# A change to a kernel

A Trainium2 kernel in raw Bass for eight cores. Each change is traced through the code before it is run; then its result is given, and at the end why.

## The inputs

From the reference program:

~~~python
D_MODEL = 1024
BATCH = 8
SEQ = 4096
DEPTH = 2
N_EVEN = (DEPTH + 1) // 2
N_ODD = DEPTH // 2
D_A = D_MODEL // 2
CONV_WIDTH = 31
CONV_PAD = CONV_WIDTH // 2
N_POOL = 4
POOL_WINDOWS = (2, 4, 8, 16)
D_B = D_MODEL // 2
G_POOL = D_B // N_POOL
N_FOURIER = 4
D_C = D_MODEL // 2
H_C = D_C // N_FOURIER
N_SGU = 4
D_D = D_MODEL // 2
H_D = D_D // N_SGU
CHUNK = 128
D_IN_EVEN = 2 * D_A + D_B
D_IN_ODD = D_C + 2 * D_D
D_MIX = D_A + D_B
D_FF = ((8 * D_MODEL // 3 + 255) // 256) * 256
EPS = 1e-6
kernel_name = "hybrid_conv_pool_fourier_sgu_encoder"
def setup_inputs(seed: int = 0) -> dict:
    key = jax.random.key(seed)
    ks = jax.random.split(key, 24)
    f32 = jnp.float32
    nrm = lambda k, shape, scale: jax.random.normal(k, shape, f32) * scale
    return {
        'x': jax.random.normal(ks[0], (BATCH, SEQ, D_MODEL), f32),
        'mix_norm_g': 1.0 + nrm(ks[1], (DEPTH, D_MODEL), 0.02),
        'ffn_norm_g': 1.0 + nrm(ks[2], (DEPTH, D_MODEL), 0.02),
        'ev_w_in': nrm(ks[3], (N_EVEN, D_MODEL, D_IN_EVEN), D_MODEL ** -0.5),
        'ev_conv_w': nrm(ks[4], (N_EVEN, CONV_WIDTH, D_A), CONV_WIDTH ** -0.5),
        'ev_conv_b': nrm(ks[5], (N_EVEN, D_A), 0.02),
        'ev_ln_g': 1.0 + nrm(ks[6], (N_EVEN, D_A), 0.02),
        'ev_ln_b': nrm(ks[7], (N_EVEN, D_A), 0.02),
        'ev_pool_w': nrm(ks[8], (N_EVEN, N_POOL, G_POOL, G_POOL), G_POOL ** -0.5),
        'ev_pool_scale': 1.0 + nrm(ks[9], (N_EVEN, N_POOL, G_POOL), 0.02),
        'ev_w_out': nrm(ks[10], (N_EVEN, D_MIX, D_MODEL), D_MIX ** -0.5),
        'od_w_in': nrm(ks[11], (N_ODD, D_MODEL, D_IN_ODD), D_MODEL ** -0.5),
        'od_fourier_w': nrm(ks[12], (N_ODD, N_FOURIER, H_C, H_C), H_C ** -0.5),
        'od_v_ln_g': 1.0 + nrm(ks[13], (N_ODD, N_SGU, H_D), 0.02),
        'od_v_ln_b': nrm(ks[14], (N_ODD, N_SGU, H_D), 0.02),
        'od_spatial_w': nrm(ks[15], (N_ODD, N_SGU, CHUNK, CHUNK), CHUNK ** -0.5),
        'od_spatial_b': 1.0 + nrm(ks[16], (N_ODD, N_SGU, CHUNK), 0.02),
        'od_w_out': nrm(ks[17], (N_ODD, D_MIX, D_MODEL), D_MIX ** -0.5),
        'ffn_w_gate': nrm(ks[18], (DEPTH, D_MODEL, D_FF), D_MODEL ** -0.5),
        'ffn_w_up': nrm(ks[19], (DEPTH, D_MODEL, D_FF), D_MODEL ** -0.5),
        'ffn_w_down': nrm(ks[20], (DEPTH, D_FF, D_MODEL), D_FF ** -0.5),
        'final_norm_g': 1.0 + nrm(ks[21], (D_MODEL,), 0.02),
    }
~~~

## The kernel

This version passes the check below. Parts that the changes do not touch are left out, as marked.

~~~python
import numpy as np
from contextlib import ExitStack
import concourse.bass as bass
import concourse.mybir as mybir
from concourse.bass_utils import run_bass_kernel_spmd
F32 = mybir.dt.float32
BF16 = mybir.dt.bfloat16
AF = mybir.ActivationFunctionType
ALU = mybir.AluOpType
S = 4096
D = 1024
DFF = 2816
# ... lines 13 to 15 left out
HJ = NJ // 2
# ... lines 17 to 19 left out
PH = 8
NB = S // PH
NG = 32
WINS = (2, 4, 8, 16)
PW = 261
ORDER = (3, 0, 1, 2)
# ... lines 26 to 39 left out
UP_OF = [GL.index((1, jp)) for up, jp in GL]
SUM_GU = [(3, 5, 2, ALU.add), (4, 3, 0, ALU.subtract), (5, 0, 5, ALU.subtract), (6, 1, 4, ALU.subtract)]
SUM_DN = [(3, 5, 0, ALU.subtract), (4, 2, 3, ALU.subtract), (5, 2, 5, ALU.subtract), (6, 1, 4, ALU.subtract)]
SUM_G = [(3, 5, 2, ALU.add), (4, 3, 0, ALU.subtract), (5, 0, 5, ALU.subtract), (6, 1, 4, ALU.subtract)]
SUM_H = [(3, 5, 0), (4, 2, 3), (5, 2, 5), (6, 1, 4)]
AHEAD = (1, 2)
PIECES = [[("d", up, d, kh) for d in range(nd) for up in range(2) for kh in range(2)] + [("w", j) for j in range(HJ)]
          for nd in AHEAD]
O_G, O_HT, O_SLOT, O_X = 0, 78848, 107520, 150528
O_XIN, O_HB, O_GBC, O_MISC = 183296, 195584, 199680, 207872
# ... lines 50 to 52 left out
O_XO0 = ([74752 + i * 4096 for i in range(6)] + [47424 + i * 4096 for i in range(4)] + [63808, 67904] +
         [i * 4096 for i in range(4)])
# ... lines 55 to 61 stand in the diff
for _s in range(NST):
    STREAM += [("d", up, d) for d in range(5) for up in range(2)] + [("s", 0), ("s", 1)]
    STREAM += [("w", PRD[p][1]) for p in DOWN]
AT = [(n + 2) % NSL for n in range(len(STREAM))]
AT[3:9] = [NSL, NSL + 1, 2, 0, NSL, 1]
BEFORE = [max([m for m in range(n) if AT[m] == AT[n]], default=-1) for n in range(len(STREAM))]
def item_of(st, g):
    return 19 * st + (g // 2 if g < 20 else g - 10)
def stream_places():
    at, nxt = {}, 5
    def more(place, done):
        nonlocal nxt
        at[place] = []
# ... lines 75 to 110 left out
class Event:
    def __init__(self, sem, step, value):
        self.sem, self.step, self.value, self.n = sem, step, value, 0
    def up(self, key):
# ... lines 115 to 120 stand in the diff
    def wait_ge(self, event, key):
        v = event.value[key] if self.counted else event.value.get(key, 0)
        if v > self.seen.get(id(event), 0):
            self.seen[id(event)] = v
            self.apart()
            self.held = event.sem, v
    def apart(self):
        if self.held is not None:
            self.eng.wait_ge(*self.held)
            self.held = None
    def carrying(self, operation):
        def issue(*args, **kw):
            held, self.held = self.held, None
            op = operation(*args, **kw)
            if held is not None:
                op._wait_ge(*held)
            return op
        return issue
# ... lines 139 to 143 left out
def make_consts():
# ... lines 145 to 149 left out
    edge = np.ones((4, 2, PH), dtype=np.float32)
# ... lines 151 to 165 left out
    sp = (32 * a[None, :] + b[:, None])
# ... lines 167 to 173 left out
IN_SHAPES = {
# ... lines 175 to 187 left out
    "gcs": [128, 2, 32, 128], "cs128": [128, 2, 128],
}
class Events:
    def __init__(self, es, nc, values):
        def event(name, step=1):
            return Event(es.enter_context(nc.semaphore(name)), step, values.setdefault(name, {}))
        def dma(name, n=None):
            return event(name, 16) if n is None else [event(name + str(i), 16) for i in range(n)]
        self.gain = dma("gain", 2)
# ... lines 197 to 199 left out
        self.pconsts = dma("pconsts")
        self.w_in = dma("w_in", 4)
# ... lines 202 to 207 stand in the diff
        self.y_in = self.c_in = dma("mixed_in", 4)
        self.xo = dma("xo", 10)
        self.xo_out = dma("xo_out", 16)
        self.slot = dma("slot", 5)
# ... lines 212 to 221 stand in the diff
        self.cv = event("cv")
        self.cs = event("cs")
# ... lines 224 to 233 left out
        self.sig = event("sig")
        self.pq = event("pq")
# ... lines 236 to 257 left out
        self.ln = event("ln")
# ... lines 259 to 270 left out
        self.fill = event("fill")
# ... lines 272 to 274 left out
        self.piece_p = event("piece_p")
# ... lines 276 to 279 left out
class Bufs:
    def __init__(self, nc, ps):
        base = (nc.sbuf_base + 31) // 32 * 32
        count = [0]
        def at(name, off, shape, dt):
            count[0] += 1
            return nc.alloc_sbuf_tensor_at("sb%d_%s" % (count[0], name), shape, dt, offset=base + off)
        end = [O_MISC]
        def misc(name, shape, dt):
            off = end[0]
            n = int(np.prod(shape[1:])) * (4 if dt is F32 else 2)
            end[0] += (n + 31) // 32 * 32
            return at(name, off, shape, dt)
        self.ps = ps
        self.ident = misc("ident", [128, 128], BF16)
        self.sel = misc("sel", [128, 128], BF16)
        self.pw = misc("pw", [128, 4, 128], BF16)
        self.evp = misc("evp", [128, NG, 3], F32)
        self.pscale = misc("pscale", [128, 4], F32)
        self.mask = misc("mask", [128, 16], F32)
        self.mhalf = misc("mhalf", [128, 4], F32)
        self.ss = misc("ss", [128, 8], F32)
        self.rs = misc("rs", [128, 8], F32)
        self.fss = misc("fss", [128, 8], F32)
        self.frs = misc("frs", [128, 8], F32)
# ... lines 305 to 310 stand in the diff
        self.hb3 = [at("hb", o, [128, D], BF16) for o in HB3]
        self.junk = at("junk", JUNK, [128, D], BF16)
        self.w_in0 = at("w_in0", 100544, [128, 8, 1536], BF16)
        self.hT0 = [at("hT", 125120 + i * 8192, [128, 8, 512], BF16) for i in range(2)]
        self.yTp = [at("yTp", o, [128, 4, PH, 256], BF16) for o in (0, 30720)]
        self.piece0 = [at("prep", 16384 + i * 7168, [128, 7, 512], BF16)[:] for i in range(2)]
        self.convv = at("convv", 47424, [128, NG * 5 * PH], F32)
        self.CW = [at("CW", o + i * 1280, [128, 5, 128], BF16)
                   for o, n in ((52544, 8), (141504, 6), (183296, 18)) for i in range(n)]
# ... lines 320 to 327 stand in the diff
        self.w_lo = at("w_lo", 62784, [128, 4, D], BF16)
        stt = at("stt", 66496, [128, 2 * NB], F32)
        self.stt = [[stt[:, 2 * b0 + i * n:2 * b0 + (i + 1) * n] for i in range(2)] for b0, n in zip(BLK0, BLKN)]
        t1 = at("t1", 70592, [128, 2, 2, BLKN[1]], F32)
        self.t1 = [at("t1", o, [128, 2, BLKN[1]], F32) for o in (100544, 102624, 104704)] + [t1[:, 0], t1[:, 1]]
        self.yTc = [at("yTc", o, [128, 4, PH, 256], BF16) for o in (123904, 150528)]
# ... lines 334 to 350 left out
        self.vln = at("vln", 111616, [128, 2, 512], F32)
        self.gcs = at("gcs", 115712, [128, 2, 32, 128], BF16)
# ... lines 353 to 358 left out
        self.A = [at("A", 78848 + i * 8192, [128, 32, 128], BF16) for i in range(2)]
# ... lines 360 to 374 left out
    def piece(self, l, k):
        if l == 0:
            return self.piece0[k % 2]
        return self.G[:, :, (10, 9, 8)[k % 4 % 3], :] if k < 12 else self.piece1[k % 2]
# ... lines 379 to 391 left out
def piece_buf(l, k):
    return k % 2 if l == 0 or k >= 12 else k % 4 % 3
def fourier_move(B, k, what, h, x):
    ps, b = B.ps, k % 8
# ... lines 396 to 402 left out
def sp_program(nc, counted, T, B, E):
    sp = Line(nc.sync, counted)
    dma = sp.behind(nc.sync.dma_start)
    x, xres, out = T["x"], T["xres"], T["out"]
    cdr, udr, ydr, gud, gus, wds = T["cdr"], T["udr"], T["ydr"], T["gud"], T["gus"], T["wds"]
# ... lines 408 to 431 left out
        dma(out=B.xin[k][:], in_=src).then_inc(*E.xin[k].up((n, pos)))
    def piece_store(l, k):
        it, buf, b = PIECES[l][k], B.piece(l, k), piece_buf(l, k)
        if it[0] == "w":
            dst = wds[l].rearrange("s p n -> p s n")[:, :, it[1] * 512:(it[1] + 1) * 512]
        else:
            dst = gud[l, it[1], it[2], it[3]].rearrange("p (s n) -> p s n", n=512)
        if l == 1 and k < 12:
            sp.wait_ge(E.piece_p, (l, k, 3))
        else:
            sp.wait_ge(E.piece_v, (l, k, 3))
        dma(out=dst, in_=buf).then_inc(*E.piece_out[b].up((l, k)))
    def xo_ld(l, t):
        k = XO[l][t]
# ... lines 446 to 452 stand in the diff
                sp.wait_ge(E.cv, (1, (1, 2, 5, 7)[t - 6]))
            if t == 23:
                sp.wait_ge(E.op, (0, 15))
            held = [n for n in range(t) if XO0[n] == k]
            if held:
                sp.wait_ge(E.xo_out[k], (0, held[-1]))
        else:
            src = nat(xres, t)
            if t == 0:
                sp.wait_ge(E.fp, ("a", 3, 28))
            if t >= 8:
                sp.wait_ge(E.xo_out[k], (1, t - 8))
            st = ORDER.index(t // 8)
            for i in (range(8) if st == 0 else (t % 8,)):
                sp.wait_ge(E.x_out[i], (0, st, i))
        dma(out=B.xo[l][k][:], in_=src).then_inc(*E.xo[t % 10].up((l, t)))
# ... lines 469 to 471 left out
        dma(out=perm(xres, t) if l == 0 else nat(xres, t), in_=B.xo[l][k][:]).then_inc(*E.xo_out[k].up((l, t)))
# ... lines 473 to 478 left out
    def u_load(tg):
# ... lines 480 to 482 left out
        sp.wait_ge(E.fill, "U")
# ... lines 484 to 486 left out
    dma(out=B.gain[0][:], in_=T["norm_g"][0]).then_inc(*E.gain[0].up(0))
# ... lines 488 to 490 left out
    for T_ in range(9):
        for j in range(4):
# ... lines 493 to 499 left out
            if u == 2:
                for o, i in ((B.convv, "ev_conv_v"), (B.mask, "mask"), (B.evp, "ev_vec"), (B.pscale, "ev_pscale"),
                             (B.edge, "edge")):
                    dma(out=o[:], in_=T[i]).then_inc(*E.consts.up(0))
# ... lines 504 to 522 left out
    def ln_step(hf, i):
        b0, v0, n = BLK0[hf], VO[hf], BLKN[hf]
        if 5 <= i < 18 and i % 4 == 1:
            c = (i - 5) // 4
            sp.wait_ge(E.silu_y, (hf, 8 * c + 7))
            for p in range(PH):
                dma(out=ydr.rearrange("(g h) p b -> p h g b", h=16)[p, :, 8 * c:8 * c + 8, b0:b0 + n],
# ... lines 530 to 536 left out
    for i in range(2 * NG + 2):
        if i == 8:
            piece_store(0, s)
            s += 1
# ... lines 541 to 548 stand in the diff
    dma(out=B.gain[0][:], in_=T["norm_g"][1]).then_inc(*E.gain[0].up(1))
    def slot_free(l, n):
        a, before = AT[n], BEFORE[n]
        if before < 0:
            if n == 0 and l == 0:
                sp.wait_ge(E.op, (0, 15))
            elif n == 0:
                sp.wait_ge(E.piece_out[1], (1, 17))
# ... lines 557 to 560 left out
        st, k = divmod(before, 19)
        if k < 12:
            sp.wait_ge(E.gu, (l, st, "P3", 2 * k + 1 if k < 10 else k + 10))
            if made_inline(l, before):
                sp.wait_ge(E.sum_out[a], (l, before))
        else:
            sp.wait_ge(E.dn, (l, st, DOWN[k - 12], 3))
    def load(l, n):
        a, it = AT[n], STREAM[n]
# ... lines 570 to 572 left out
        if it[0] == "d":
            v = B.weights(a)
            if it[2] < AHEAD[l]:
                if n < 4:
                    for h in range(2):
                        k = PIECES[l].index(("d", it[1], it[2], h))
                        sp.wait_ge(E.piece_out[piece_buf(l, k)], (l, k))
            else:
                m = STREAM.index(it)
                sp.wait_ge(E.sum_out[AT[m]], (l, m))
            for h in range(2):
                dma(out=v[:, h], in_=gud[l, it[1], it[2], h].rearrange("p (s n) -> p s n", n=512)
                    ).then_inc(*E.slot[a].up((l, n)))
        elif it[0] == "s":
            m = STREAM.index(it)
            sp.wait_ge(E.sum_out[AT[m]], (l, m))
            dma(out=B.single(a), in_=gus[l, it[1]]).then_inc(*E.slot[a].up((l, n)))
# ... lines 590 to 599 stand in the diff
            if t >= 3 and t + FAR[l] < NT:
                xo_ld(l, t + FAR[l])
# ... lines 602 to 610 stand in the diff
        load(l, 1)
        for n in (2, 3, 4):
            load(l, n)
    def ffn(l):
        nn = 2 * l + 1
        def sum_store(n):
            a, it = AT[n], STREAM[n]
            sp.wait_ge(E.wsum, (l, n))
            if it[0] == "s":
                dma(out=gus[l, it[1]], in_=B.single(a)).then_inc(*E.sum_out[a].up((l, n)))
            else:
                v = B.weights(a)
                for h in range(2):
                    dma(out=gud[l, it[1], it[2], h].rearrange("p (s n) -> p s n", n=512), in_=v[:, h]
# ... lines 625 to 631 left out
        def x_store(st, i):
            if l == 0:
                dst = group_rows(0, st, i)
                sp.wait_ge(E.acc, (l, st, "P3", i) if i < 4 else (l, st, "P4", i - 4))
            else:
                dst = nat(out, ORDER[st] * 8 + i)
# ... lines 638 to 649 left out
        for st in range(NST):
            for g in range(NJ + 1):
# ... lines 652 to 667 left out
                elif l == 0:
                    if g == 9:
                        sp.wait_ge(E.hb, (1, 31))
                        dma(out=B.gain[0][:], in_=T["norm_g"][2]).then_inc(*E.gain[0].up(2))
# ... lines 672 to 696 left out
        dma(out=cdr[t * 128:(t + 1) * 128, :], in_=B.cst[t % 4][:]).then_inc(*E.c_out[t % 4].up(("c", t)))
    def c_load(q):
# ... lines 699 to 701 left out
        if q == 0:
            for i in range(8):
# ... lines 704 to 710 stand in the diff
            u = 4 * T_ + j
# ... lines 712 to 721 left out
            if w % 4 == 2 and w > 2 and s < len(PIECES[1]):
                piece_store(1, s)
# ... lines 724 to 727 left out
    dma(out=B.gain[0][:], in_=T["norm_g"][3]).then_inc(*E.gain[0].up(3))
    sp.wait_ge(E.tr, (2, 31))
    dma(out=B.gain[1][:], in_=T["norm_g"][4]).then_inc(*E.gain[1].up(4))
# ... lines 731 to 735 left out
def pool_program(nc, counted, T, B, E):
    pool = Line(nc.gpsimd, counted)
    memset, dma = pool.behind(nc.gpsimd.memset), pool.behind(nc.gpsimd.dma_start)
    tensor_tensor, tensor_scalar = pool.carrying(nc.gpsimd.tensor_tensor), pool.carrying(nc.gpsimd.tensor_scalar)
    def root(n, pos):
# ... lines 741 to 746 left out
        tensor_scalar(out=B.rs[:, c], in0=B.ss[:, c], scalar1=float(EPS), scalar2=None, op0=ALU.add
# ... lines 748 to 750 left out
    def piece_load(l, k):
        it, buf, b = PIECES[l][k], B.piece(l, k), piece_buf(l, k)
        if k in (12, 13) and l == 1:
            pool.wait_ge(E.dn, (0, 3, "P4", 3))
        elif l == 1 and k < 12:
            st = 1 + k // 4
# ... lines 757 to 763 stand in the diff
            w = T["ffn_w_down"][l]
            r0, r1 = it[1] * 128, (it[1] + HJ) * 128
            pairs = [(buf[:, 0], w[r0:r0 + 128, 0:512]), (buf[:, 5], w[r0:r0 + 128, 512:1024]),
                     (buf[:, 1], w[r1:r1 + 128, 0:512]), (buf[:, 2], w[r1:r1 + 128, 512:1024])]
        else:
            pairs = raw_gu(T, l, it, buf)
        for o, i in pairs:
            dma(out=o, in_=i).then_inc(*E.piece[b].up((l, k)))
    def piece_sums(l, k):
        buf, b = B.piece(l, k), piece_buf(l, k)
        seq = SUM_DN if PIECES[l][k][0] == "w" else SUM_GU
        pool.wait_ge(E.piece[b], (l, k))
        for i, (o, x, y, op) in enumerate(seq):
            if i:
                pool.wait_ge(E.piece_p, (l, k, i - 1))
            tensor_tensor(out=buf[:, o], in0=buf[:, x], in1=buf[:, y], op=op).then_inc(*E.piece_p.up((l, k, i)))
    def load_inline(l, n):
        a, it = AT[n], STREAM[n]
        before = BEFORE[n]
        if before >= 0:
            pool.wait_ge(E.gu, (l, 0, "P3", 2 * before + 1))
            if made_inline(l, before):
                pool.wait_ge(E.sum_out[a], (l, before))
        elif l == 0:
            pool.wait_ge(E.op, (0, 31))
            if n in (3, 4):
# ... lines 790 to 796 stand in the diff
        if it[0] == "s":
            pairs = raw_gu(T, l, it, B.single(a).rearrange("p (s n) -> p s n", n=512))
        else:
            v = B.weights(a)
            pairs = raw_gu(T, l, it + (0,), v[:, 0]) + raw_gu(T, l, it + (1,), v[:, 1])
        for o, i in pairs:
            dma(out=o, in_=i).then_inc(*E.raw[a].up((l, n)))
    dma(out=B.ident[:], in_=T["ident"]).then_inc(*E.ident.up(0))
    memset(B.mhalf[:], -0.5).then_inc(*E.fill.up("mhalf"))
    memset(B.ones[:], 1.0).then_inc(*E.fill.up("ones"))
    wv = T["ev_w_in"].rearrange("(k p) n -> p k n", p=128)
    for kk in (0, 2, 4, 6):
        dma(out=B.w_in0[:, kk:kk + 2, 0:1024], in_=wv[:, kk:kk + 2, 0:1024]).then_inc(*E.w_in[0].up(0))
    pool.wait_ge(E.fill, "mhalf")
    root(0, 0)
    root(0, 1)
    dma(out=B.w_in0[:, :, 1024:1536], in_=wv[:, :, 1024:1536]).then_inc(*E.w_in[1].up(0))
    root(0, 2)
# ... lines 815 to 823 stand in the diff
        g = cwn
        if g >= NG:
            return
        cwn += 1
        if g == 0:
            pool.wait_ge(E.consts, 0)
# ... lines 830 to 836 stand in the diff
    s = 0
    for T_ in range(9):
        for j in range(4):
# ... lines 840 to 842 left out
            if u == 2:
                for o, i in ((B.sel, "sel"), (B.pw, "ev_pool_w"), (B.sbrow, "od_spatial_b")):
                    dma(out=o[:], in_=T[i]).then_inc(*E.pconsts.up(0))
            if u >= 4 and u % 3 == 1 and T_ < 8:
                piece_load(0, s)
# ... lines 848 to 851 left out
                build_cw()
# ... lines 853 to 872 stand in the diff
        for n in (2, 3, 4):
            if made_inline(l, n):
                load_inline(l, n)
    def ffn(l):
        nn = 2 * l + 1
        def final_root(st, i):
            c = slice(i, i + 1)
# ... lines 880 to 882 left out
            tensor_scalar(out=B.frs[:, c], in0=B.fss[:, c], scalar1=float(EPS), scalar2=None, op0=ALU.add
# ... lines 884 to 926 left out
    w1 = T["od_w_in"].rearrange("(k p) n -> p k n", p=128)
    run_out(0)
    ffn(0)
    def v_root(t):
# ... lines 931 to 934 left out
        tensor_scalar(out=B.vrs[:, k, :], in0=B.mv[:, t % 4, :, 1], scalar1=float(EPS), scalar2=None, op0=ALU.add
                      ).then_inc(*E.veps.up(t))
        pool.wait_ge(E.veps, t)
        tensor_tensor(out=B.vrs[:, k, :], in0=B.vrs[:, k, :], in1=B.mhalf[:], op=ALU.pow).then_inc(*E.vrs.up(t))
# ... lines 939 to 945 stand in the diff
        if t >= 6:
            pool.wait_ge(E.sgu, t - 6)
        tensor_tensor(out=vn[:], in0=vt[:], in1=B.vln[:, 1, :], op=ALU.add).then_inc(*E.vn.up(t))
    pool.wait_ge(E.dn, (0, 3, "P4", 3))
    dma(out=B.swT[:], in_=T["od_spatial_wT"]).then_inc(*E.sw.up(0))
# ... lines 951 to 957 stand in the diff
            u = 4 * T_ + j
# ... lines 959 to 965 left out
            if w % 4 == 0 and s < len(PIECES[1]):
                piece_load(1, s)
                s += 1
    pool.wait_ge(E.proj, ("v", 31))
    dma(out=B.w_out1[:], in_=T["od_w_out"].rearrange("(k p) n -> p k n", p=128)).then_inc(*E.w_out[2].up(0))
    run_out(1)
    ffn(1)
def pe_program(nc, counted, B, E):
    pe = Line(nc.tensor, counted)
    ps, mm = B.ps, pe.carrying(nc.tensor.matmul)
# ... lines 976 to 988 left out
    def ag(tg, c):
        k = 4 * tg + c
        b0 = (0, 2, 4)[k % 3]
# ... lines 992 to 1016 left out
    for T_ in range(9):
# ... lines 1018 to 1033 left out
    def conv(hf, g):
        b = cv_bank()
        n, b0 = BLKN[hf], BLK0[hf]
# ... lines 1037 to 1077 left out
    def lhs0(n):
        q, p = divmod(n, PH)
        hf, i = divmod(q, 2)
        bs = slice(i * 128, (i + 1) * 128)
        return [B.yTc[hf][:, c, p, bs] for c in range(4)] + [B.yTp[hf][:, g, p, bs] for g in range(4)]
    def lhs1(t):
        ts = slice(t * 128, (t + 1) * 128)
        return [B.yTf[h][:, ts] for h in range(4)] + [B.yTv[:, g, ts] for g in range(4)]
    def out_proj(l, t):
        b = (0, 2, 4)[t % 3]
        lhs, w = (lhs0(t), B.w_out0) if l == 0 else (lhs1(t), B.w_out1)
        if l == 0 and t in (0, 8):
            for c in range(4):
                pe.wait_ge(E.y_in[c], t // 8)
# ... lines 1092 to 1098 stand in the diff
                pe.wait_ge(*f_out(key))
        if t >= 3:
# ... lines 1101 to 1116 left out
    def ffn(l):
# ... lines 1118 to 1157 left out
        for st in range(NST):
            for g in range(NJ + 1):
                m = g - 1
                if g < NJ:
                    A, Bb, C = g % 2, 2 + g % 2, 4 + g % 2
# ... lines 1163 to 1286 left out
    def sgu(t):
        b = sgu_bank(E.gate, t)
        if t == 0:
            pe.wait_ge(E.sw, 0)
            pe.wait_ge(E.fill, "ones")
# ... lines 1292 to 1297 left out
    def m3_make(h):
        b = sgu_bank(E.m3, (h, 5))
        if h == 0:
            pe.wait_ge(E.dft, 0)
# ... lines 1302 to 1304 left out
    for T_ in range(1, 10):
# ... lines 1306 to 1341 left out
    def f_y(h, b0):
        b = fo_bank(("y", h, b0))
        if b0 == 0:
            for g0 in range(28, -4, -4):
                pe.wait_ge(*f_out(("a", h, g0)))
        A = B.A[h % 2]
        for i in range(2):
            f = b0 + i
# ... lines 1350 to 1352 left out
            op = mm(o, lhsT=A[:, fr, :], rhs=re, start=True, stop=f in (0, 16))
            if f not in (0, 16):
                im = B.m3[:, h, 2:4, :] if f < 16 else B.m3[:, h, 4:6, :]
                op = mm(o, lhsT=A[:, 16 + fr, :], rhs=im.rearrange("p s d -> p (s d)"), start=False, stop=True)
        op.then_inc(*E.fp.up(("y", h, b0)))
# ... lines 1358 to 1364 stand in the diff
            o = ps[:, b, i * 128:(i + 1) * 128]
            mm(o, lhsT=B.Y[:, b0 + i, 0:128], rhs=B.gcs[:, 0, b0 + i, :], start=True, stop=False)
            op = mm(o, lhsT=B.Y[:, b0 + i, 128:256], rhs=B.gcs[:, 1, b0 + i, :], start=False, stop=True)
        op.then_inc(*E.fp.up(("z", h, b0)))
# ... lines 1369 to 1372 left out
def act_program(nc, counted, B, E):
    act = Line(nc.scalar, counted)
    ps, activation = B.ps, act.carrying(nc.scalar.activation)
# ... lines 1376 to 1396 left out
    def tr_hT(n, pos, hT):
# ... lines 1398 to 1400 left out
        activation(out=hT[:, 4:8, cs], in_=psv[:, 4:8, :], func=AF.Copy).then_inc(*E.tr_a.up((n, pos)))
    def tr_top(n, pos):
# ... lines 1403 to 1408 left out
        elif n == 3 and pos == 0:
            act.wait_ge(E.piece_out[0], (1, 18))
        activation(out=B.hTs[:, 0 if ti < 4 else 5, :, cs], in_=psv[:, 0:4, :], func=AF.Copy
# ... lines 1412 to 1419 left out
    def pproj(tg, g):
        b = (4 * tg + g) % 6
        h, j = divmod(tg, 4)
        act.wait_ge(E.pp, (tg, g))
# ... lines 1424 to 1435 stand in the diff
    sq(0, 2)
    for T_ in range(9):
# ... lines 1438 to 1481 left out
    def ln_step(hf, i):
        if 1 <= i < 17:
            act.wait_ge(E.ln, (hf, i - 1))
# ... lines 1485 to 1621 left out
    def c_out(t):
# ... lines 1623 to 1626 left out
        activation(out=B.cst[t % 4][:], in_=ps[:, b, :], func=AF.Copy).then_inc(*E.c.up(t))
# ... lines 1628 to 1646 left out
    for T_ in range(1, 10):
# ... lines 1648 to 1667 left out
    for k, (what, h, x) in enumerate(FOURIER):
        if k % 2:
            out, src = fourier_move(B, k, what, h, x)
            act.wait_ge(E.fp, (what, h, x))
            activation(out=out, in_=src, func=AF.Copy).then_inc(*E.f_a.up((what, h, x)))
    run_out(1)
    ffn(1)
def dve_program(nc, counted, B, E):
    dve = Line(nc.vector, counted)
    ps = B.ps
    psv = ps[:, 6:8, :].rearrange("p b (c n) -> p (b c) n", n=128)
# ... lines 1679 to 1684 stand in the diff
        dve.wait_ge(E.gain[0], n)
# ... lines 1686 to 1691 left out
        scalar_tensor_tensor(out=B.hb(n, pos)[:], in0=x[:], scalar=B.rs[:, pos % 8:pos % 8 + 1], in1=B.gain[0][:],
                             op0=ALU.mult, op1=ALU.mult).then_inc(*E.hb.up((n, pos)))
    def tr_bottom(n, pos):
        ti = NORM[n][pos] % 8
        cs = slice(ti % 4 * 128, (ti % 4 + 1) * 128)
# ... lines 1697 to 1700 left out
        elif n == 3 and pos == 4:
            dve.wait_ge(E.piece_out[0], (1, 18))
# ... lines 1703 to 1711 left out
    def piece_sums(l, k):
        buf, b = B.piece(l, k), piece_buf(l, k)
        seq = SUM_DN if PIECES[l][k][0] == "w" else SUM_GU
        dve.wait_ge(E.piece[b], (l, k))
        for i, (o, x, y, op) in enumerate(seq):
            if i:
                dve.wait_ge(E.piece_v, (l, k, i - 1))
            tensor_tensor(out=buf[:, o], in0=buf[:, x], in1=buf[:, y], op=op).then_inc(*E.piece_v.up((l, k, i)))
    def u_gate(tg, c):
        k = 4 * tg + c
        b0 = (0, 2, 4)[k % 3]
        dve.wait_ge(E.sig, (tg, c))
        if tg >= 2:
            dve.wait_ge(E.u_out[tg % 2], tg - 2)
# ... lines 1726 to 1786 stand in the diff
    for T_ in range(9):
        for j in range(4):
# ... lines 1789 to 1792 left out
                u_gate(T_ - 1, j)
# ... lines 1794 to 1800 stand in the diff
                    piece_sums(0, s - 1)
# ... lines 1802 to 1807 stand in the diff
        tensor_scalar(out=B.pw[:, g, :], in0=B.pw[:, g, :], scalar1=B.pscale[:, g:g + 1], scalar2=None, op0=ALU.mult
                      ).then_inc(*E.pw.up(g))
    def conv_out(g, b):
        dve.wait_ge(E.cv, (1, g))
        tensor_scalar(out=B.U[:, g, VO[1]:VO[1] + BLKN[1]], in0=ps[:, b, 0:BLKN[1]], scalar1=B.evp[:, g, 0:1], scalar2=None,
                      op0=ALU.add).then_inc(*E.v_v.up((1, g)))
    def stat_end(hf):
# ... lines 1815 to 1817 left out
        tensor_tensor(out=var[:], in0=ps[:, b + 1, 0:BLKN[hf]], in1=var[:], op=ALU.subtract).then_inc(*E.var.up(hf))
# ... lines 1819 to 1822 left out
    def ln_step(hf, i):
# ... lines 1824 to 1833 left out
        tensor_tensor(out=t1, in0=B.U[:, 2 * i:2 * i + 2, VO[hf]:VO[hf] + n], in1=mean, op=ALU.subtract
                      ).then_inc(*E.ln.up((hf, i, "centred")))
        dve.wait_ge(E.ln, (hf, i, "centred"))
        tensor_tensor(out=t1, in0=t1, in1=inv, op=ALU.mult).then_inc(*E.ln.up((hf, i)))
    pq = pooling(1)
    cvn = 0
    step = 0
    for i in range(2 * NG + 2):
        if i < 2 * NG:
# ... lines 1843 to 1860 stand in the diff
        if i >= 37:
# ... lines 1862 to 1865 left out
    def out_proj(l, t):
# ... lines 1867 to 1869 left out
        dve.wait_ge(E.op, (l, t))
# ... lines 1871 to 1886 stand in the diff
                stt(nn, t - 26)
# ... lines 1888 to 1892 left out
    def ffn(l):
# ... lines 1894 to 1907 left out
        def addb(st, g, what, after, b):
# ... lines 1909 to 1911 left out
            tensor_tensor(out=x, in0=x, in1=ps[:, b, :], op=ALU.add).then_inc(*E.addb.up((l, st, g, what)))
        def g_free(st, g, jp):
# ... lines 1914 to 1920 stand in the diff
                if jp in (7, 8) and made_inline(l, 4):
# ... lines 1922 to 1926 left out
            elif l == 0 and jp >= 8:
                for k in range(4):
                    if (10, 9, 8)[k % 3] == jp:
                        dve.wait_ge(E.piece_out[k % 3], (1, 4 * (st - 1) + k))
        def mul(st, g, what, pos):
# ... lines 1932 to 1936 left out
            tensor_tensor(out=G[:, GP[pos], jp, :], in0=X[:, XSLOT[g, what], :], in1=X[:, XSLOT[GATE_OF[g], what], :],
                          op=ALU.mult).then_inc(*E.mul.up((l, st, g, what)))
        def mul4(st, g):
# ... lines 1940 to 1942 left out
            tensor_tensor(out=G[:, GP[1], jp, :], in0=X[:, XSLOT[GATE_OF[g], "x4"], :], in1=ps[:, g % 2, :],
                          op=ALU.mult).then_inc(*E.mul.up((l, st, g, "x4")))
# ... lines 1945 to 1959 left out
        def scale(st, i):
            x = X[:, 2 * i:2 * i + 2, :].rearrange("p a n -> p (a n)")
            dve.wait_ge(E.gain[1], 4)
# ... lines 1963 to 2050 left out
    def vnorm(t):
        c, k = t % 4, t % 8
        dve.wait_ge(E.vrs, t)
        for h in range(4):
            hs = slice(h * 128, (h + 1) * 128)
            tensor_scalar(out=B.vt[c][:, hs], in0=B.vt[c][:, hs], scalar1=B.mv[:, c, h, 0:1],
                          scalar2=B.vrs[:, k, h:h + 1], op0=ALU.subtract, op1=ALU.mult).then_inc(*E.vc.up((t, h)))
    def gate(t, b):
        dve.wait_ge(E.sgu, t)
        tensor_tensor(out=B.yTv[:, :, t * 128:(t + 1) * 128], in0=ps[:, b, :].rearrange("p (h q) -> p h q", h=4),
                      in1=B.uT[t // 4 % 2][:, :, t % 4 * 128:(t % 4 + 1) * 128], op=ALU.mult).then_inc(*E.gate.up(t))
    s = 12
    sgn = 0
    for T_ in range(1, 10):
# ... lines 2065 to 2093 left out
def program(values, counted):
    nc = bass.Bass("TRN2", target_bir_lowering=False)
    T = {}
    for name, shp in IN_SHAPES.items():
        T[name] = nc.dram_tensor(name, shp, F32, kind="ExternalInput").ap()
    T["out"] = nc.dram_tensor("out", [S, D], F32, kind="ExternalOutput").ap()
    for name, shp, dt in (("xres", [S, D], F32), ("cdr", [S, 512], BF16), ("udr", [512, PH, NB], BF16),
                          ("ydr", [512, PH, NB], BF16), ("gud", [2, 2, 5, 2, 128, 7 * 512], BF16),
                          ("gus", [2, 2, 128, 7 * 512], BF16), ("wds", [2, 7, 128, HJ * 512], BF16)):
        T[name] = nc.dram_tensor(name, shp, dt, kind="Internal").ap()
    with ExitStack() as es:
        ps = es.enter_context(nc.psum_tensor("ps", [128, 8, 512], F32))
        B = Bufs(nc, ps)
        E = Events(es, nc, values)
# ... lines 2108 to 2162 left out
~~~

## The check

Each version is built for the chip and then run in the instruction-level simulator with its race detector on. The run must end, and the outputs must be finite and agree with the reference within bounds. A version can fail by a data race, a semaphore race, a deadlock, NaN or inf, wrong values, a read of memory that it has not written, or a refusal by the build. The simulator fills memory that was never written with NaN and refuses most reads of bytes that still belong to an earlier tile.

## Change 1, to the kernel above

~~~diff
--- before.py
+++ after.py
@@ -55,7 +55,7 @@
 XO0 = [0, 1, 2, 3, 4, 5, 6, 7, 8, 9, 0, 1, 2, 3, 4, 5, 6, 7, 8, 9, 0, 10, 11, 12, 13, 14, 15, 6, 7, 8, 9, 0]
 XO = (XO0, [t % 8 for t in range(NT)])
 LN1 = ((0, 1, 2, 3), (4, 5, 6), (7, 8, 9), (10, 11, 12), (13, 14, 15), (16, 17, 18))
-PIECE_T = (6, 9, 12, 15, 18)
+LATE = 10
 FAR = (7, 4)
 BLK0, BLKN, VO = (0, 254), (254, 258), (0, 258)
 STREAM = []
@@ -115,6 +115,8 @@
         self.n += self.step
         self.value[key] = self.n
         return self.sem, self.step
+    def name(self, key):
+        self.value[key] = self.n
 class Line:
     def __init__(self, eng, counted):
         self.eng, self.counted, self.seen, self.held = eng, counted, {}, None
@@ -202,6 +204,7 @@
         self.w_out = dma("w_out", 3)
         self.piece = dma("piece", 3)
         self.piece_out = dma("piece_out", 3)
+        self.late_out = dma("late_out", 2)
         self.u_out = dma("u_out", 2)
         self.u_in = self.x = dma("rows_in", 8)
         self.y_out = self.c_out = dma("mixed_out", 4)
@@ -212,10 +215,9 @@
         self.raw = dma("raw", 5)
         self.sum_out = dma("sum_out", 5)
         self.x_out = dma("x_out", 8)
-        self.vln = dma("vln")
+        self.vln = self.gain[1]
         self.sw = dma("sw")
         self.dft = dma("dft")
-        self.twiddle = dma("twiddle")
         self.tr = event("tr")
         self.ag = event("ag")
         self.pp = event("pp")
@@ -305,6 +307,7 @@
         self.vrs = misc("vrs", [128, 8, 4], F32)
         self.sbrow = misc("sbrow", [1, 512], BF16)
         self.ones = misc("ones", [1, 128], BF16)
+        self.carry = misc("carry", [128, 4], F32)
         self.xin = [at("xin", O_XIN + i * 4096, [128, D], F32) for i in range(3)]
         self.gain = [at("gain", O_GBC + i * 4096, [128, D], F32) for i in range(2)]
         self.hb2 = [at("hb", o, [128, D], BF16) for o in HB2]
@@ -320,8 +323,8 @@
         self.tmp = [at("tmp", 62784 + i * 2048, [128, 512], F32) for i in range(2)]
         self.ucm = [at("ucm", 66880 + i * 4096, [128, 4, 512], BF16) for i in range(2)]
         self.edge = at("edge", 75072, [128, 4, 2, PH], F32)
-        self.Pq = [at("Pq", o, [128, 4, PH, PW], BF16) for o in (30720, 75328)]
-        self.Wt = [at("Wt", 92032 + i * 4256, [128, PH, 133], F32) for i in range(2)]
+        self.Pq = [at("Pq", o, [128, 4, PW, PH], BF16) for o in (30720, 75328)]
+        self.Wt = [at("Wt", 92032 + i * 4256, [128, 133 * PH], F32) for i in range(2)]
         self.U = at("U", 149696, [128, NG, NB + 4], BF16)
         self.vq = [at("vq", o, [128, BLKN[1]], BF16) for o in (140288, 140832, 106784, 182720)]
         self.w_out0 = at("w_out0", 107520, [128, 8, D], BF16)
@@ -446,7 +449,7 @@
         if l == 0:
             src = perm(x, t)
             if t == 0:
-                sp.wait_ge(E.pool, "end")
+                sp.wait_ge(E.pool, ("end", 1, 1))
             elif t == 6:
                 sp.wait_ge(E.cw, NG - 1)
             if t in (6, 7, 8, 9):
@@ -541,8 +544,8 @@
         if i >= 37:
             ln_step(0, step)
             step += 1
-        if i in (37, 38, 40, 42, 44, 46):
-            xo_ld(0, (37, 38, 40, 42, 44, 46).index(i))
+        if 49 <= i < 55:
+            xo_ld(0, i - 49)
     for t in range(6, 10):
         xo_ld(0, t)
     sp.wait_ge(E.cv, (1, 31))
@@ -590,10 +593,9 @@
         else:
             if n < 19:
                 for k in range(len(PIECES[l]) - 2, len(PIECES[l])):
-                    sp.wait_ge(E.piece_out[piece_buf(l, k)], (l, k))
+                    sp.wait_ge((E.late_out if l == 0 else E.piece_out)[piece_buf(l, k)], (l, k))
             dma(out=B.slot[a][:, 0:HJ * 512], in_=wds[l, it[1]]).then_inc(*E.slot[a].up((l, n)))
     def run_out(l):
-        nonlocal s
         for t in range(NT):
             if t >= 1:
                 xo_st(l, t - 1)
@@ -602,9 +604,6 @@
             if l == 0 and t < len(LN1):
                 for i in LN1[t]:
                     ln_step(1, i)
-            if l == 0 and t - 1 in PIECE_T:
-                piece_store(0, s)
-                s += 1
             if t == 16:
                 load(l, 0)
         xo_st(l, NT - 1)
@@ -704,7 +703,7 @@
                 sp.wait_ge(E.x_out[i], (0, 3, i))
         dma(out=B.ctm[q * 32:(q + 1) * 32, :, :], in_=view[q * 32:(q + 1) * 32, :, :]).then_inc(*E.c_in[q].up("c"))
     sp.wait_ge(E.dn, (0, 3, "P5", 3))
-    dma(out=B.vln[:], in_=T["od_vln"]).then_inc(*E.vln.up(0))
+    dma(out=B.vln[:], in_=T["od_vln"]).then_inc(*E.vln.up("vln"))
     s = 12
     for T_ in range(1, 10):
         for j in range(4):
@@ -757,7 +756,7 @@
             if k % 4 < 3:
                 pool.wait_ge(E.dn, (0, st - 1, "P4", 3))
         if k >= 2 and (l == 0 or k >= 14):
-            pool.wait_ge(E.piece_out[b], (l, k - 2))
+            pool.wait_ge((E.late_out if l == 0 and k - 2 >= LATE else E.piece_out)[b], (l, k - 2))
         elif l == 1 and k % 4 == 3 and k < 12:
             pool.wait_ge(E.piece_out[b], (l, k - 3))
         if it[0] == "w":
@@ -790,7 +789,7 @@
                 for t in range(21, 32):
                     pool.wait_ge(E.xo_out[XO0[t]], (0, t))
                 for k in (13, 14):
-                    pool.wait_ge(E.piece_out[k % 2], (0, k))
+                    pool.wait_ge(E.late_out[k % 2], (0, k))
                 pool.wait_ge(E.hb, (1, 7))
         else:
             pool.wait_ge(E.op, (1, 31))
@@ -815,9 +814,8 @@
     memset(B.U[:, :, 0:2], 0.0)
     memset(B.U[:, :, NB + 2:NB + 4], 0.0).then_inc(*E.fill.up("U"))
     for i in range(2):
-        memset(B.Wt[i][:], 0.0).then_inc(*E.fill.up("Wt"))
-        memset(B.Pq[i][:, :, :, 0:3], 0.0)
-        memset(B.Pq[i][:, :, :, 259:PW], 0.0).then_inc(*E.fill.up("Pq"))
+        memset(B.Pq[i][:, :, 0:3, :], 0.0)
+        memset(B.Pq[i][:, :, 259:PW, :], 0.0).then_inc(*E.fill.up("Pq"))
     cwn = 0
     def build_cw():
         nonlocal cwn
@@ -830,7 +828,6 @@
         if g == 14:
             pool.wait_ge(E.hb, (0, 31))
             pool.wait_ge(E.tr, (0, 31))
-            pool.wait_ge(E.u, (7, 3))
         tensor_tensor(out=B.CW[g][:].rearrange("p o (f h) -> p (o f) h", h=16),
                       in0=B.convv[:, g * 40:(g + 1) * 40].unsqueeze(2).to_broadcast([128, 40, 16]),
                       in1=B.mask[:].unsqueeze(1).to_broadcast([128, 40, 16]), op=ALU.mult).then_inc(*E.cw.up(g))
@@ -853,20 +850,26 @@
     wo = T["ev_w_out"].rearrange("(k p) n -> p k n", p=128)
     while cwn < NG:
         build_cw()
-        if cwn == 24:
+        if cwn == 28:
             pool.wait_ge(E.u_out[0], 6)
             dma(out=B.w_lo[:], in_=wo[:, 4:8, :]).then_inc(*E.w_out[0].up(0))
     pool.wait_ge(E.pp, (7, 3))
     dma(out=B.w_out0[:, 0:4, :], in_=wo[:, 0:4, :]).then_inc(*E.w_out[1].up(0))
-    piece_load(0, s)
-    s += 1
+    def piece_store(k):
+        it, b = PIECES[0][k], piece_buf(0, k)
+        pool.wait_ge(E.piece_p, (0, k, 3))
+        dma(out=T["wds"][0].rearrange("s p n -> p s n")[:, :, it[1] * 512:(it[1] + 1) * 512], in_=B.piece(0, k)
+            ).then_inc(*E.late_out[b].up((0, k)))
+    piece_load(0, LATE)
+    pool.wait_ge(E.ln, (0, 12))
+    for k in range(LATE, len(PIECES[0])):
+        if k + 1 < len(PIECES[0]):
+            piece_load(0, k + 1)
+        piece_sums(0, k)
+        piece_store(k)
     def run_out(l):
-        nonlocal s
         nn = 2 * l + 1
         for t in range(NT):
-            if l == 0 and t in PIECE_T[:-1]:
-                piece_load(0, s)
-                s += 1
             if t >= 25:
                 root(nn, t - 25)
         root(nn, 7)
@@ -939,7 +942,7 @@
     def v_affine(t):
         vt, vn = B.vt[t % 4], B.vn[t % 6]
         if t == 0:
-            pool.wait_ge(E.vln, 0)
+            pool.wait_ge(E.vln, "vln")
         pool.wait_ge(E.vc, (t, 3))
         tensor_tensor(out=vt[:], in0=vt[:], in1=B.vln[:, 0, :], op=ALU.mult).then_inc(*E.vg.up(t))
         pool.wait_ge(E.vg, t)
@@ -951,7 +954,7 @@
     for o, i in ((B.f32, "f32"), (B.cs128, "cs128"), (B.fw, "od_fourier_w")):
         dma(out=o[:], in_=T[i]).then_inc(*E.dft.up(0))
     for i in range(2):
-        dma(out=B.gcs[:, i], in_=T["gcs"][:, i]).then_inc(*E.twiddle.up(0))
+        dma(out=B.gcs[:, i], in_=T["gcs"][:, i]).then_inc(*E.dft.up(0))
     s = 12
     for T_ in range(1, 10):
         for j in range(4):
@@ -1092,7 +1095,11 @@
             if t == 0:
                 pe.wait_ge(E.w_out[1], 0)
                 pe.wait_ge(E.folded, 7)
-                pe.wait_ge(E.pool, "end")
+                pe.wait_ge(E.pool, ("end", 0, 1))
+            else:
+                pe.wait_ge(E.pool, ("end", 1, 0))
+        if (l, t) == (0, 16):
+            pe.wait_ge(E.pool, ("end", 1, 1))
         if l == 1 and t == 0:
             pe.wait_ge(E.w_out[2], 0)
             for key in FOURIER[-2:]:
@@ -1358,7 +1365,7 @@
     def f_z(h, b0):
         b = fo_bank(("z", h, b0))
         if (h, b0) == (0, 0):
-            pe.wait_ge(E.twiddle, 0)
+            pe.wait_ge(E.dft, 0)
         for y in (b0, b0 + 2):
             pe.wait_ge(*f_out(("y", h, y)))
         for i in range(4):
@@ -1424,12 +1431,12 @@
         if j == 0:
             act.wait_ge(E.fill, "Pq")
         P = B.Pq[h]
-        op = activation(out=P[:, g, 2 * j:2 * j + 2, 3:259], in_=ps[:, b, :].rearrange("c (p b) -> c p b", p=2),
-                        func=AF.Copy)
+        op = activation(out=P[:, g, 3:259, 2 * j:2 * j + 2].rearrange("c b p -> c p b"),
+                        in_=ps[:, b, :].rearrange("c (p b) -> c p b", p=2), func=AF.Copy)
         op.then_inc(*E.pq.up((tg, g)))
         if j == 3 and h == 0:
             act.wait_ge(E.pq, (tg, g))
-            activation(out=B.Pq[1][:, g, :, 0:3], in_=P[:, g, :, 256:259], func=AF.Copy
+            activation(out=B.Pq[1][:, g, 0:3, :], in_=P[:, g, 256:259, :], func=AF.Copy
                        ).then_inc(*E.pq.up((tg, g, "edge")))
     sq(0, 0)
     sq(0, 1)
@@ -1679,6 +1686,7 @@
     tensor_tensor, tensor_scalar = dve.carrying(nc.vector.tensor_tensor), dve.carrying(nc.vector.tensor_scalar)
     scalar_tensor_tensor = dve.carrying(nc.vector.scalar_tensor_tensor)
     tensor_copy, reciprocal = dve.carrying(nc.vector.tensor_copy), dve.carrying(nc.vector.reciprocal)
+    tensor_tensor_scan = dve.carrying(nc.vector.tensor_tensor_scan)
     bn_stats, bn_aggr = dve.carrying(nc.vector.bn_stats), dve.carrying(nc.vector.bn_aggr)
     def stt(n, pos):
         x = B.x_of(n, pos)
@@ -1726,61 +1734,60 @@
         tensor_tensor(out=B.ucm[tg % 2][:, c, :], in0=B.tmp[k % 2][:], in1=ps[:, b0, :], op=ALU.mult
                       ).then_inc(*E.u.up((tg, c)))
     steps = [0]
-    def pooled(key=None):
+    def pooled():
         steps[0] += 1
-        return E.pool.up(steps[0] if key is None else key)
+        return E.pool.up(steps[0])
     def pool_ops(h, r, g):
         o0, o1 = ((3, 130), (130, 258))[r] if h == 0 else ((2, 130), (130, 259))[r]
-        n, base = o1 - o0, o0 - 2
-        P = B.Pq[h][:, g, :, base:base + n + 4]
-        c, lo, hi = slice(1, n + 3), slice(0, n + 2), slice(2, n + 4)
-        dst = 0
-        A = P
-        def add(o, a, b):
-            tensor_tensor(out=B.Wt[dst][:, o[0], o[1]], in0=A[:, a[0], a[1]], in1=A[:, b[0], b[1]], op=ALU.add
-                          ).then_inc(*pooled())
+        n, f0, w = o1 - o0, PH * o0, WINS[g]
+        pre = w // 2 if (h, r) == (0, 0) and g else 0
+        P, Wt = B.Pq[h][:, g], B.Wt[r]
+        tokens = P.rearrange("c b p -> c (b p)")
+        first, length = f0 - pre, PH * n + pre
+        W = Wt[:, PH - pre:PH + PH * n]
+        comes, goes = (tokens[:, first + d:first + d + length] for d in (w // 2 - 1, -1 - w // 2))
+        last = PH + PH * (127 if h == 0 else 128) - 1
         for j in range(4):
             dve.wait_ge(E.pq, (4 * h + j, g))
         dve.wait_ge(E.pq, (3, g, "edge"))
-        dve.wait_ge(E.fill, "Wt")
         if steps[0]:
             dve.wait_ge(E.pool, steps[0])
-        add((slice(1, 8), c), (slice(0, 7), c), (slice(1, 8), c))
-        add((slice(0, 1), c), (slice(7, 8), lo), (slice(0, 1), c))
+        if g == 0:
+            tensor_tensor(out=W, in0=comes, in1=tokens[:, first - 1:first - 1 + length], op=ALU.add
+                          ).then_inc(*pooled())
+        else:
+            before = 0.0 if (h, r) == (0, 0) else B.carry[:, g:g + 1] if r == 0 else B.Wt[0][:, last:last + 1]
+            tensor_tensor_scan(W, comes, goes, before, ALU.add, ALU.subtract).then_inc(*pooled())
         yield
-        for lev in range(g):
-            dve.wait_ge(E.pool, steps[0])
-            A = B.Wt[dst]
-            dst = 1 - dst
-            s = 1 << lev
-            if s < 4:
-                add((slice(s, 8 - s), c), (slice(0, 8 - 2 * s), c), (slice(2 * s, 8), c))
-            add((slice(0, s), c), (slice(8 - s, 8), lo), (slice(s, 2 * s), c))
-            add((slice(8 - s, 8), c), (slice(8 - 2 * s, 8 - s), c), (slice(0, s), hi))
-            yield
-        W = B.Wt[dst][:, :, 0:n + 4]
         dve.wait_ge(E.pool, steps[0])
-        for e_, hr, i in ((0, (0, 0), 2), (1, (1, 1), 130)):
+        if g and (h, r) == (0, 1):
+            tensor_copy(out=B.carry[:, g:g + 1], in_=Wt[:, PH + PH * n - 1:PH + PH * n]).then_inc(*pooled())
+        for e_, hr, i in ((0, (0, 0), 0), (1, (1, 1), 128)):
             if (h, r) == hr:
                 dve.wait_ge(E.consts, 0)
-                tensor_tensor(out=W[:, :, i:i + 1], in0=W[:, :, i:i + 1], in1=B.edge[:, g, e_, :].unsqueeze(2),
-                              op=ALU.mult).then_inc(*pooled())
+                at = slice(PH + PH * i, PH + PH * (i + 1))
+                tensor_tensor(out=Wt[:, at], in0=Wt[:, at], in1=B.edge[:, g, e_, :], op=ALU.mult
+                              ).then_inc(*pooled())
                 dve.wait_ge(E.pool, steps[0])
-        def out(y, b0, i0, m, key=None):
-            scalar_tensor_tensor(out=B.yTp[y][:, g, :, b0:b0 + m], in0=W[:, :, i0:i0 + m], scalar=1.0 / WINS[g],
-                                 in1=P[:, :, i0:i0 + m], op0=ALU.mult, op1=ALU.subtract).then_inc(*pooled(key))
+        def out(y, b0, i0, m):
+            scalar_tensor_tensor(out=B.yTp[y][:, g, :, b0:b0 + m],
+                                 in0=Wt[:, PH + PH * i0:PH + PH * (i0 + m)].rearrange("c (b p) -> c p b", p=PH),
+                                 scalar=1.0 / w, in1=P[:, o0 + i0:o0 + i0 + m, :].rearrange("c b p -> c p b"),
+                                 op0=ALU.mult, op1=ALU.subtract).then_inc(*pooled())
         if h == 0:
-            out(0, o0 - 3, 2, n)
+            out(0, o0 - 3, 0, n)
         elif r == 0:
-            out(0, 255, 2, 1)
-            out(1, 0, 3, n - 1)
+            out(0, 255, 0, 1)
+            out(1, 0, 1, n - 1)
         else:
-            out(1, o0 - 3, 2, n, "end" if g == 3 else None)
+            out(1, o0 - 3, 0, n)
     def pooling(h):
-        for r in range(2):
-            for g in range(4):
+        for g in range(4):
+            for r in range(2):
                 yield from pool_ops(h, r, g)
                 yield
+                if g == 3:
+                    E.pool.name(("end", h, r))
     stt(0, 0)
     stt(0, 1)
     s = 0
@@ -1794,7 +1801,7 @@
             if T_ >= 5:
                 if T_ == 5 and j == 0:
                     pq = pooling(0)
-                for _ in range(2 if T_ < 8 else 1):
+                if T_ < 8:
                     next(pq, None)
             if u >= 4 and u % 3 == 1 and T_ < 8:
                 if s > 0:
@@ -1802,6 +1809,7 @@
                 s += 1
     for _ in pq:
         pass
+    piece_sums(0, s - 1)
     for g in range(4):
         dve.wait_ge(E.consts, 0)
         dve.wait_ge(E.pconsts, 0)
@@ -1843,18 +1851,11 @@
             if i >= NG and i % NG % 3:
                 conv_out(i - NG, cvn % 4)
             cvn += 1
-        if i < 34:
+        if i < 22 or i >= 38:
             next(pq, None)
-        if i in (10, 20):
-            next(pq, None)
-        if i == 2:
-            piece_sums(0, s - 1)
-            s += 1
         if 20 <= i < 28:
             cvn += 1
         if i == 34:
-            for _ in pq:
-                pass
             stat_end(0)
         if i == 36:
             stat_root(0)
@@ -1871,16 +1872,12 @@
         tensor_tensor(out=xo[:], in0=xo[:], in1=ps[:, b:b + 2, :].rearrange("p b n -> p (b n)"), op=ALU.add
                       ).then_inc(*E.opj.up((l, t)))
     def run_out(l):
-        nonlocal s
         nn = 2 * l + 1
         for t in range(NT):
             if l == 0 and t < len(LN1):
                 for i in LN1[t]:
                     ln_step(1, i)
             out_proj(l, t)
-            if l == 0 and t in PIECE_T:
-                piece_sums(0, s - 1)
-                s += 1
             if t >= 27:
                 tr_bottom(nn, t - 27)
             if t >= 26:
@@ -1914,7 +1911,7 @@
             if st == 0 and l == 0:
                 if jp == 0:
                     for k in (13, 14):
-                        dve.wait_ge(E.piece_out[k % 2], (0, k))
+                        dve.wait_ge(E.late_out[k % 2], (0, k))
                 for t in ((23, 24, 25, 26, 27, 28, 21, 22) if jp == 0 else (29, 30) if jp == 1 else (31,) if jp == 7 else ()):
                     dve.wait_ge(E.xo_out[XO0[t]], (0, t))
             if st == 0:
~~~

### Trace

1. Hunks in order.
- `PIECE_T` becomes `LATE = 10`; `Event.name` records the current count under a key.
- Events: `late_out` (2 DMA semaphores) is new; `vln` aliases `gain[1]`; `twiddle` goes.
- Buffers: `carry` [128,4] fp32; `Pq` becomes [4, PW, PH]; `Wt` becomes flat [133*PH].
- SP: `xo_ld(0,0)` waits `("end",1,1)`; loads of `xo` 0..5 move to i=49..54; last `wds` waits use `late_out`; layer-0 stores leave `run_out`; vln load is keyed `"vln"`.
- Pool: `piece_load` and `load_inline` use `late_out`; the Wt memset goes; `build_cw` loses `pool.wait_ge(E.u, (7, 3))`; the `w_lo` load moves from cwn 24 to 28; pieces 10..14 are loaded, summed and stored on Pool; `gcs` counts on `dft`.
- PE: split waits on `pool`; `f_z` waits `dft`. ACT: new `Pq` layout.
- DVE: scan-based pooling; `piece_sums(0, 9)` moves ahead of the fold; `next(pq)` schedule changes; `late_out` waits.

2. Pieces. HJ = 11, so `PIECES[0]` has 4 + 11 = 15 entries. Loads occur at u = 4, 7, ..., 31: ten loads, k = 0..9. DVE sums 0..8 in the loop and then `piece_sums(0, s - 1)` with s = 10 does 9. SP stores 9 at i = 8 through `piece_v`. Pool takes 10..14. `piece_load(0,10)` waits `piece_out[0]` (0,8); 11 waits `piece_out[1]` (0,9); 12 waits `late_out[0]` (0,10), 14 waits (0,12). Sums of 10 wait `piece[0]`, each step waits `piece_p`, the store waits `(0,k,3)`. Does waiting `late_out` for 13 and 14 cover stores 4..9 in `wds`? Pool waited for (0,8) and (0,9) before loading 10 and 11, so it does.

3. Is `pool.wait_ge(E.ln, (0, 12))` a cycle? DVE reaches `ln_step(0,12)` at i = 49; the CW tiles and the weight loads it needs precede that wait in Pool's order. No cycle shows.

4. Aliased semaphores. `dft` now totals 5 × 16 = 80; both waits ask for 80, and the five DMAs follow one another on Pool with nothing waited between. `gain[1]` reaches 16 for `"vln"` and 32 for key 4. Could the second load's increments satisfy the first wait? The second is issued after `E.tr (2,31)`, and PE's `sgu` work consuming `vn` sits in the same loops; those loop lines are left out, so this is only plausible, not proven.

5. Scan arithmetic, w = 16, (h,r) = (0,0): o0 = 3, f0 = 24, pre = 8, n = 127. first = 16, length = 1024, goes starts at 16 − 9 = 7, comes at 16 + 7 = 23. The window ending before token 16 covers tokens up to 22, all in the zeroed rows 0..2, so the initial 0.0 is right. r = 1 begins from `Wt[0][last]`, last = 8 + 1016 − 1 = 1023, the final element of r = 0. (0,1) saves `Wt[8 + 1024 − 1]` into `carry`, the value at block 257; (1,0) starts at block 2 of `Pq[1]`, which is block 258 of the first half. Highest token read at (1,1): 259·8 − 1 + 7 = 2078 < 2088. Edge scaling touches the first or last eight tokens and spares `last`. The scan computes (comes + state) − goes into fp32 SBUF. The unzeroed `Wt` is read only where W wrote it.

6. `E.pool` names. Each op gives two yields; sixteen `next` calls reach the last yield and the seventeenth records `("end",1,1)`. `i < 22` gives 22 calls, so it ends at i = 16. For h = 0, twelve calls and the drain. PE t = 0..7 needs b up to 127, made by (0,0) and (0,1): `("end",0,1)`. t = 8 needs b = 255, made by (1,0). t = 16 needs `yTp[1]` b = 127, made by (1,1), waited at (0,16). `yTp[1]` overlays `Pq[0]`, last read by pooling(0) and by ACT's edge copies; each op waits `(3, g, "edge")`. Closed.

7. The removed wait `u(7,3)`. Which accesses did it guard? First, CW tiles 14..31: 183296 + 18·1280 = 206336, covering `xin`, `hb` and `gain`. Their layer-0 reads end by `hb (0,31)` and `tr (0,31)`, still waited. So the CW writes survive the removal.

8. Second, what follows on Pool: `pool.wait_ge(E.u_out[0], 6)`, then the DMA into `w_lo`. `w_lo` is [128,4,1024] bf16 at 62784: 8192 bytes, 62784..70976. `tmp` is 62784 + i·2048 of 2048 bytes each: 62784..66880, wholly inside. `ucm[0]` is 66880..70976, also inside. `u_out[0]` 6 proves that group 6's store from `ucm[0]` is done. What proves `tmp` is free?

9. `u_gate(tg, c)` reads `in0=B.tmp[k % 2][:]` with k = 4·tg + c. The last trips are tg = 7, k = 28..31, run at T_ = 8 by `u_gate(T_ - 1, j)`, and ACT's `sig` (7,c) feeds them. `u(7,3)` is their completion. `u_out[0]` 6 follows `u(6,3)` only. `hb (0,31)` and `tr (0,31)` come earlier: group 7's matmuls need tile 31 transposed first, so these precede `u(7,0)`.

10. Does any other Pool wait order it? `build_cw` is fully printed: consts, then `hb` and `tr` at g = 14. The last `piece_load(0,9)`, at u = 31, waits `piece_out[1]` (0,7), whose DVE sums run at u = 28, before T_ = 8. `E.pp (7,3)` stands after the `w_lo` DMA. Moving from cwn 24 to 28 only adds elapsed time; four more Pool instructions carry no dependence on DVE or ACT. The Trainium skill, in its architecture overview, says the engines run independently and synchronize only through semaphores. The left-out lines 840–842 and 848–851 in the Pool loop could hold a wait, but nothing printed supplies one.

11. So the `w_lo` load's DMA writes to 62784..66880 have no order against DVE's read of `tmp` for (7,0..3), nor against ACT's writes there. Removing the `u(7,3)` wait removed the only printed order.

12. Remaining places. `xo` 0..5 at 74752..99328 overlay `edge`, `Pq[1]` and `Wt`; `("end",1,1)` covers them. `carry` is 16 bytes of misc, padded to 32. ACT's `Pq` output is a strided bf16 write to SBUF, legal. The DVE G writes wait `late_out` 13 and 14.

13. Weighing. Piece bookkeeping, scan arithmetic and split waits hold. The `w_lo` load against `tmp` is an unordered write against a read, met late in the first projection phase, before any output. The aliased `gain[1]` semaphore is a weaker concern and comes later. The forecast is a data race; the chief doubt is a wait in the left-out Pool lines.

Verdict before the run: it fails with a data race (chance of passing: 22 in 100).

### Result

The version failed with a data race.

~~~text
RaceCondition: Single-core race (core 0)
WRITE(sb82_w_lo_124) without proper synchronization with prior op READ(sb68_tmp_110) which is DVE instruction #115, but this WRITE is only synchronized with DVE instructions through #113. The current op is SDMA packets on SWDGE queue 0 (qPoolDynamic) engines 0,1,2,3,4,5,6,7,8,9,10,11,12,13,14,15 (#49 on engine 0).
Prior Instruction I-17833 : DVE TensorTensor wait:S[sig]>=30 out=[dt.bfloat16@sb70_ucm_112_set+512:[[2048, 128], [1, 512]]] in=[dt.float32@sb68_tmp_110_set:[[512, 128], [1, 512]], dt.float32@ps_set+2048:[[4096, 128], [1, 512]]] op=AluOpType.mult  update:S[u]++1
Current Instruction I-1857 :  PL DMACopy out=[dt.bfloat16@sb82_w_lo_124_set:[[4096, 128], [1024, 4], [1, 1024]]] in=[dt.float32@ev_w_out_set+524288:[[1024, 128], [131072, 4], [1, 1024]]] queue=qPoolDynamic mode=Copy oob_is_err=True cce_op=AluOpType.bypass single_packet=False ant_dge_precooked=False  update:S[w_out0]+=16
~~~

## Trying a fix

Steps 8 to 11 found this fault. `S[sig]>=30` marks `u_gate(7, 1)`, k = 29, reading `tmp[1]`; its 2048 bytes at 64832 lie inside `w_lo`. The load is ordered only through DVE #113, while that read is #115; `u_out[0]` 6 does not cover group 7.

~~~diff
--- before.py
+++ after.py
@@ -852,4 +852,5 @@
         build_cw()
         if cwn == 28:
+            pool.wait_ge(E.u, (7, 3))
             pool.wait_ge(E.u_out[0], 6)
             dma(out=B.w_lo[:], in_=wo[:, 4:8, :]).then_inc(*E.w_out[0].up(0))
~~~

The count of `u` at (7, 3) follows all four reads of `tmp` in the last group, and each of those follows its `sig`, so the `w_lo` load comes after both engines' uses. The CW tiles stay free of the wait, as the change intended. The unchanged kernel made Pool wait for this count earlier, so a deadlock is unlikely. Left to doubt are the scan pooling and the shared `gain[1]` semaphore, which the first fault may have hidden. Chance of passing: 85 in 100.

The patched version passed the check.

The patched version passed, which confirms that the added wait orders the `w_lo` load after the last group's reads; it was not run on a chip. It cures the fault, and no second place shows it. "The CW tiles stay free of the wait" is false for tiles 28 to 31, which Pool builds after it; tiles 14 to 27 stay free. That overlap is given up.

## Why change 1 failed

The rule is in the Trainium skill's architecture overview: engines synchronize only through semaphores, and unsynced access to the same memory is a real hazard. Before the change, `pool.wait_ge(E.u, (7, 3))` in the `g == 14` branch of `build_cw` preceded the load at `cwn == 24`, so it protected `tmp` although it sat with the CW writes. A chip could likewise overwrite `tmp` before DVE reads it (not run).

The trace in hindsight. The forecast of a data race was right. Steps 8 to 11 decided it: the byte overlap, the unguarded group 7 and the lost `u` wait. Steps 4 and 10 rested partly on left-out lines. The result settles step 10's doubt: no hidden Pool wait orders that read. The patched version passes with the `gain[1]` alias and the `E.ln` (0, 12) wait unchanged, so the check objected to neither. The message's "through #113" is not traced to a line here.

To carry over. When a change removes a wait beside one write, list every later instruction that relied on it, on that engine and on the engines that wait for its later counts, and compare byte ranges of overlaid buffers with what each remaining wait actually proves finished.
